# A change to a kernel

A Trainium2 kernel in Tile. Each change is traced through the code before it is run; then its result is given, and at the end why.

## The inputs

From the reference program:

~~~python
D_MODEL = 1024
BATCH = 1
SEQ = 512
DEPTH = 2
MLA_HEADS = 8
MLA_NOPE_DIM = 128
MLA_ROPE_DIM = 64
MLA_V_DIM = 128
MLA_Q_RANK = 384
MLA_KV_RANK = 256
ROPE_THETA = 10000.0
SWA_Q_HEADS = 16
SWA_KV_HEADS = 4
SWA_HEAD_DIM = 64
WINDOW = 128
REL_BUCKETS = 32
REL_MAX_DIST = 128
D_FF = 4 * D_MODEL
BLOCK = 128
LN_EPS = 1e-5
RMS_EPS = 1e-6
kernel_name = 'yoco_mla_swa_sink_t5_deepnorm'
_drawn_inputs = setup_inputs
def setup_inputs(seed: int = 0) -> dict:
    key = jax.random.key(seed)
    ks = jax.random.split(key, 20)
    n_a = DEPTH // 2
    n_b = DEPTH - n_a
    beta = (8 * DEPTH) ** -0.25
    f32 = jnp.float32
    def nrm(k, shape, fan_in, gain=1.0):
        return jax.random.normal(k, shape, f32) * (gain * fan_in ** -0.5)
    in_w = MLA_Q_RANK + MLA_KV_RANK + MLA_ROPE_DIM
    kv_k = nrm(ks[8], (D_MODEL, 1, SWA_KV_HEADS * SWA_HEAD_DIM), D_MODEL)
    kv_v = nrm(ks[9], (D_MODEL, 1, SWA_KV_HEADS * SWA_HEAD_DIM), D_MODEL, beta)
    return {
        'x': jax.random.normal(ks[0], (BATCH, SEQ, D_MODEL), f32),
        'mla_w_in': nrm(ks[1], (n_a, D_MODEL, in_w), D_MODEL),
        'mla_g_q': 1.0 + 0.05 * jax.random.normal(ks[2], (n_a, MLA_Q_RANK), f32),
        'mla_g_kv': 1.0 + 0.05 * jax.random.normal(ks[3], (n_a, MLA_KV_RANK), f32),
        'mla_w_uq': nrm(ks[4], (n_a, MLA_Q_RANK, MLA_HEADS, MLA_NOPE_DIM + MLA_ROPE_DIM), MLA_Q_RANK),
        'mla_w_uk': nrm(ks[5], (n_a, MLA_KV_RANK, MLA_HEADS, MLA_NOPE_DIM), MLA_KV_RANK),
        'mla_w_uv': nrm(ks[6], (n_a, MLA_KV_RANK, MLA_HEADS, MLA_V_DIM), MLA_KV_RANK, beta),
        'mla_w_o': nrm(ks[7], (n_a, MLA_HEADS * MLA_V_DIM, D_MODEL), MLA_HEADS * MLA_V_DIM, beta),
        'kv_w_shared': jnp.concatenate([kv_k, kv_v], axis=1).reshape(D_MODEL, 2 * SWA_KV_HEADS * SWA_HEAD_DIM),
        'swa_w_q': nrm(ks[10], (n_b, D_MODEL, SWA_Q_HEADS * SWA_HEAD_DIM), D_MODEL),
        'swa_sinks': 0.5 * jax.random.normal(ks[11], (n_b, SWA_Q_HEADS), f32),
        'swa_w_o': nrm(ks[12], (n_b, SWA_Q_HEADS * SWA_HEAD_DIM, D_MODEL), SWA_Q_HEADS * SWA_HEAD_DIM, beta),
        'rel_bias': 0.5 * jax.random.normal(ks[13], (REL_BUCKETS, SWA_Q_HEADS), f32),
        'mlp_w_up': nrm(ks[14], (DEPTH, D_MODEL, D_FF), D_MODEL),
        'mlp_w_down': nrm(ks[15], (DEPTH, D_FF, D_MODEL), D_FF, beta),
        'ln_mix_g': 1.0 + 0.05 * jax.random.normal(ks[16], (DEPTH, D_MODEL), f32),
        'ln_mix_b': 0.02 * jax.random.normal(ks[17], (DEPTH, D_MODEL), f32),
        'ln_mlp_g': 1.0 + 0.05 * jax.random.normal(ks[18], (DEPTH, D_MODEL), f32),
        'ln_mlp_b': 0.02 * jax.random.normal(ks[19], (DEPTH, D_MODEL), f32),
    }
def setup_inputs(seed=0):
    import zlib
    import numpy as np
    out = dict(_drawn_inputs(seed))
    spreads = {}
    factors = {'mla_g_q': 8.0, 'mla_g_kv': 8.0, 'mla_w_uk': 2.722, 'swa_sinks': 22.926, 'rel_bias': 4.223}
    for name, (base, spread) in spreads.items():
        noise = np.random.default_rng([zlib.crc32(name.encode()), seed]).standard_normal(out[name].shape)
        drawn = base * np.exp(spread * noise) if base else spread * noise
        out[name] = __import__('jax').numpy.asarray(drawn.astype(out[name].dtype))
    for name, factor in factors.items():
        out[name] = (out[name] * factor).astype(out[name].dtype)
    return out
~~~

## The kernel

This version passes the check below. Parts that the changes do not touch are left out, as marked.

~~~python
import math
from contextlib import ExitStack
import numpy as np
import concourse.bass as bass
from concourse import mybir
F32 = mybir.dt.float32
F32R = mybir.dt.float32r
AF = mybir.ActivationFunctionType
ALU = mybir.AluOpType
PSUM = bass.MemoryType.PSUM
DRAM = bass.MemoryType.DRAM
P = 128
D = 1024
S = 512
NT = S // P
# ... lines 16 to 20 left out
NFF = 4
# ... lines 22 to 24 left out
MLA_SCALE = (NOPE + ROPE) ** -0.5
SWA_SCALE = SHD ** -0.5
NEG = -3.0e38
LN_EPS, RMS_EPS = 1e-5, 1e-6
BANDW = 384
POOL_O, POOL_SO = (0, 2), (0, 1, 2, 6, 7)
# ... lines 31 to 41 stand in the diff
        xp = top.enter_context(tc.tile_pool(name="xp", bufs=1))
        sp = top.enter_context(tc.tile_pool(name="sp", bufs=1))
# ... lines 44 to 49 stand in the diff
            n_names[0] += 1
            return f"{s}_{n_names[0]}"
        def bank(cols=512, tag="mm", bufs=6):
            return ps.tile([P, cols], F32, tag=tag, bufs=bufs, name=nm(tag), padded_shape=[P, 512])
        def tbank():
            return bank(512, "tr", 2)
        def f32(ap):
            return ap.bitcast(F32)
        def split(dst_h, dst_l, src, engine=None, keep=False):
            high = nc.scalar.activation(dst_h, src, AF.Copy)
            if keep:
                pe(high)
            with behind(state.pop("open", None)):
                low = (engine or nc.vector).tensor_sub(dst_l, src, f32(dst_h))
            if pinned[0] and engine is None:
# ... lines 65 to 71 stand in the diff
            for ins in pair or ():
                both.enter_context(tc.issue_after(ins.ins))
            return both
        def pin(ins):
            if pinned[0]:
                pe(ins)
        def group(dst, pairs, first=True, last=True, **kw):
            for i, (st, mv) in enumerate(pairs):
                pe(nc.tensor.matmul(
                    dst, st, mv, start=first and i == 0, stop=last and i == len(pairs) - 1, **kw
                ))
        def three(sh, sl, mh, ml):
            return [(sh, mh), (sh, ml), (sl, mh)]
        stream, off_ring, later, preloads = [], [], [], []
        fetchers, at_hand, fetched = {}, {}, set()
        def tiles_of_weights(aside=None):
            if aside:
                return aside()
            wh = wp.tile([P, 1024], F32R, tag="wh", bufs=4, name=nm("wh"))
            wl = wp.tile([P, 1024], F32R, tag="wl", bufs=4, name=nm("wl"))
            return wh, wl
        def raw_tile():
            return wp.tile([P, 1024], F32, tag="raw", bufs=2, name=nm("raw"))
        def queue(name, ap, low=nc.vector, after=None):
            index = len(stream)
            def make(pieces=1, between=None):
                cols = ap.shape[-1]
                raw = at_hand.pop(index) if index in at_hand else raw_tile()
                wh, wl = tiles_of_weights()
# ... lines 101 to 110 left out
            def fetch(raw):
                at_hand[index] = raw
                fetched.add(index)
                pe(nc.sync.dma_start(raw[:, : ap.shape[-1]], ap))
# ... lines 115 to 125 left out
        def queue_seven(name, key, chunk):
# ... lines 127 to 130 left out
                        quads[a] = xp.tile([P, 4, 512], F32, tag="xt", bufs=8, name=nm("wq"))
                    elif (key, a) == ("U", "b"):
                        quads[a] = gp.tile([P, 4, 512], F32, tag="gb", bufs=1, name=nm("wq"))
                    else:
                        quads[a] = mlp_pool[0].tile([P, 4, 512], F32, tag="quad" + a, bufs=1, name=nm("wq"))
# ... lines 136 to 177 left out
            def alone(jp, aside=None):
                raw = raw_tile()
                pe(nc.sync.dma_start(raw.rearrange("p (a b) -> p a b", a=2), chunk(1, 0, jp)))
                wh, wl = tiles_of_weights(aside)
# ... lines 182 to 184 left out
            of = {
                1: lambda jp, aside=None: loaded("a", jp, (0, 0), 0, 1, aside=aside),
                5: lambda jp: grown("a", jp, 1, 1),
                6: lambda jp: grown("a", jp, 1, 0),
                4: lambda jp: grown("a", jp),
                2: alone,
                3: lambda jp: loaded("b", jp, (1, 1), 0, 1),
                7: lambda jp: grown("b", jp),
            }
            def add(n, asides=(None, None)):
                for jp, aside in enumerate(asides):
                    make = (lambda jp=jp, aside=aside: of[n](jp, aside)) if aside else (lambda jp=jp: of[n](jp))
                    stream.append((name, make))
                    off_ring.append(aside is not None)
# ... lines 199 to 205 stand in the diff
        for kp in range(4):
            queue("w_kv", io["w_kv"][kp])
        for kp in range(4):
            queue("w_q", io["w_q"][kp])
        queue("w_uv", io["w_uv"][0])
        queue("w_h", io["w_h"][0])
        queue("w_qr", io["w_qr"][0], nc.gpsimd)
        queue("w_qr", io["w_qr"][1][:, 0:512], nc.gpsimd)
        second_head = len(stream)
        for h in range(1, H):
            if h == 4:
                queue("w_uv", io["w_uv"][1])
            queue("w_h", io["w_h"][h], nc.gpsimd, {1: "cq", 2: "q", 3: "qr"}.get(h))
# ... lines 219 to 243 stand in the diff
        first_v = len(stream)
        for half_ in range(2):
            queue("w_v", io["w_v"][half_], after="norm")
        for m in range(8):
            queue("w_sq", io["w_sq"][m], nc.gpsimd if m > 1 else nc.vector)
        first_so = len(stream)
        for c in range(8):
            queue("w_so", io["w_so"][c], nc.gpsimd if c in POOL_SO else nc.vector, "sinks" if c == 3 else None)
        mlp_stream(1)
        ready = {}
        state = {"next": 0, "at": 0, "hold": 0}
# ... lines 255 to 258 left out
        def prepare(n):
            state["hold"] += n
            while state["next"] < state["hold"]:
                prep(state["next"])
                state["next"] += 1
        def weights(name):
# ... lines 265 to 272 left out
            got, wh, wl = ready.pop(i)
# ... lines 274 to 276 left out
            hs = [xp.tile([P, 4, S], F32R, tag="xt", bufs=8, name=nm("xth")) for _ in range(2)]
            ls = [xp.tile([P, 4, S], F32R, tag="xt", bufs=8, name=nm("xtl")) for _ in range(2)]
            return hs, ls
        class Feat:
            def __init__(self):
                self.hs, self.ls = xt_pair()
# ... lines 283 to 286 left out
            def turn(self, t):
                turn_tokens(t, self)
# ... lines 289 to 294 left out
        xraw = [xp.tile([P, 4, S], F32, tag="xt", bufs=8, name=nm("xraw")) for _ in range(2)]
# ... lines 296 to 321 left out
        spare = [xp.tile([P, 2, 1024], F32, tag="xt", bufs=8, name=nm("spare")) for _ in range(2)]
        prep(1, 2, lambda j: load_x(2 + j, 1))
        for kp in range(2, 4):
# ... lines 325 to 332 left out
        ident = cp.tile([P, P], F32, name="ident")
# ... lines 334 to 354 left out
        xs = [None] * NT
        def load_gb(which, l):
            if which == "mix":
                gb = [mlp_pool[0].tile([P, D], F32, tag=tag, bufs=1, name=nm("gb")) for tag in ("a12", "a22")]
            else:
                both = gp.tile([P, 2, D], F32, tag="gb", bufs=1, name=nm("gb"))
                gb = [both[:, 0, :], both[:, 1, :]]
            for to, of in zip(gb, "gb"):
                pe(nc.sync.dma_start(to, io[f"ln_{which}_{of}"][l].partition_broadcast(P)))
            return gb
        def last_tokens(gb):
            mp = mlp_pool[0]
            minus, diag = [mp.tile([P, P], F32, name=nm(name)) for name in ("minus", "diag")]
# ... lines 368 to 388 stand in the diff
            stats[t] = None
            r = rsqrt_of(mv[:, 1:2])
            while t == 0 and later:
# ... lines 392 to 401 stand in the diff
                pt = tbank().rearrange("p (a b) -> p a b", a=4)
                for a in range(4):
                    k = n * 4 + a
                    pe(nc.tensor.transpose(pt[:, a, :], xs[t][:, k * P : (k + 1) * P], ident))
                dst.last = split(dst.hs[n][:, :, tk], dst.ls[n][:, :, tk], pt)
        class Pair:
            def __init__(self, hs, ls):
                self.hs, self.ls = hs, ls
            def h(self, k, cols):
                return self.hs[k // 4][:, k % 4, cols]
            def l(self, k, cols):
                return self.ls[k // 4][:, k % 4, cols]
        class TokMajor:
            def __init__(self, src, evac, name):
                self.src, self.evac, self.name = src, evac, name
                self.w, self.b, self.done = [], {}, set()
            def group(self, b, t, kp, w, cols=slice(0, 512)):
                tk = slice(t * P, (t + 1) * P)
                wh, wl = w
                for kk in range(2):
                    k, c = 2 * kp + kk, slice(kk * 512 + cols.start, kk * 512 + cols.stop)
                    group(b, three(self.src.h(k, tk), self.src.l(k, tk), wh[:, c], wl[:, c]), k == 0, k == 7)
            def part(self, t, kp):
# ... lines 425 to 430 left out
                if kp == 3:
                    self.evac(t, slice(0, 512), self.b[t])
            def finish(self, gb=None, dst=None, early=None, gb_at=None):
                for kp in range(4):
                    for t in range(NT):
                        if (t, kp) not in self.done:
                            self.part(t, kp)
                    if kp == gb_at:
                        gb = gb()
                if gb is not None:
                    ws = [weights(self.name) for _ in range(4)]
# ... lines 442 to 470 stand in the diff
                    bs = [bank() for _ in range(NT)]
                    for kp in range(4):
                        w = weights(self.name)
                        for t in range(NT):
                            self.group(bs[t], t, kp, w)
                    for t in range(NT):
                        self.evac(t, slice(512, D), bs[t])
        def run_steps(units, ahead, scores, turn, mix, fill, per, lag, rest):
            total = sum(f[0] for f in fill)
# ... lines 480 to 501 left out
        def count(t, c):
            n = 256 if t == NT - 1 else 512
            if stats[t] is None:
                stats[t] = sp.tile([P, D // n, 6], F32, tag="bn", bufs=4, name=nm("bn"), padded_shape=[P, 4, 6])
            for i in range(c.start // n, c.stop // n):
                pin(nc.vector.bn_stats(stats[t][:, i, :], xs[t][:, i * n : (i + 1) * n]))
                if i == 0:
                    m2 = stats[t][:, 0, 2:3]
                    pin(nc.vector.tensor_scalar(m2, m2, LN_EPS * D, None, ALU.add))
        def add_scaled(t, c, b):
            pin(nc.vector.scalar_tensor_tensor(xs[t][:, c], xs[t][:, c], ALPHA, b, ALU.mult, ALU.add))
        def add_plain(t, c, b):
            nc.vector.tensor_add(xs[t][:, c], b, xs[t][:, c])
# ... lines 515 to 517 left out
        def add_last(t, c, b):
            add_plain(t, c, b)
            count(t, c)
        def feat_major(src, w, dst, cols=slice(0, S), ks=range(KD)):
# ... lines 522 to 548 left out
            def __init__(self, mp):
                self.mp = mp
            def scratch(self):
                return self.mp.tile([P, 4, 256], F32, tag="uv", bufs=3, name=nm("uv"))
            def sum(self, n, a11, a12, a21, a22):
                if n == 5:
                    self.a = self.scratch()
                    nc.vector.tensor_sub(self.a, a21, a22)
                    return self.a
                if n == 3:
                    nc.vector.tensor_sub(self.a, self.a, a11)
                    self.b = self.scratch()
                    nc.vector.tensor_add(self.b, a12, self.a)
                    return self.b
                if n == 7:
                    nc.vector.tensor_sub(self.b, a11, a21)
                    return self.b
                return {1: a11, 2: a12, 4: a22, 6: self.a if n == 6 else None}[n]
        class XFactors(Factors):
            def __init__(self, mp):
                super().__init__(mp)
                self.tiles = {}
                self.xf = [None] * 2
# ... lines 572 to 575 left out
                    self.tiles[tile] = xp.tile([P, 2, 4, 256], F32R, tag="xt", bufs=8, name=nm(("xth", "xtl")[p]))
                return self.tiles[tile][:, at[1]]
            def turn(self, t):
# ... lines 579 to 584 left out
                    self.xf[half_] = self.mp.tile([P, 2, 4, 256], F32R, tag="fac", bufs=3, name=nm("xf"))
# ... lines 586 to 605 left out
                if t == NT - 1:
                    for i in (1, 0):
                        tk = slice(i * P, (i + 1) * P)
                        if i == 0:
                            with tc.issue_after(self.low[1].ins):
                                nc.vector.tensor_add(self.b[:, :, tk], self.b[:, :, tk], self.a[:, :, tk])
                        state["s4"] = split(self.part(3, 0)[:, :, tk], self.part(3, 1)[:, :, tk], self.b[:, :, tk], keep=True)
                    state["hold"] = len(stream)
            def rest(self):
                a11, _, a21, a22 = [f32(self.xf[i][:, n]) for i in range(2) for n in range(2)]
                with behind(state["last"]):
                    state["s2", 0] = (nc.vector.tensor_sub(self.a, self.a, a11),)
                    state["s2", 1] = split(self.part(6, 0), self.part(6, 1), self.a)
# ... lines 619 to 625 stand in the diff
            def take(t, c, b):
                nc.vector.tensor_sub(xs[t][:, c], xs[t][:, c], b)
            class Block:
                def __init__(self, q):
                    self.q = q
                    self.g = {}
                    self.banks = {}
                    self.down = Factors(mp)
                    self.fac = {}
                def bank(self, key, i):
                    if (key, i) not in self.banks:
                        self.banks[key, i] = tbank() if key == ("U", 6) else bank()
                    return self.banks[key, i]
# ... lines 639 to 642 left out
                def up(self, n):
# ... lines 644 to 647 left out
                    key = {3: 3}.get(n) or own_bank[n]
                    for j in range(4):
                        b = self.bank(("U", key), j // 2)
                        wh, wl = w[j // 2]
# ... lines 652 to 663 left out
                def up_out(self, n, i):
                    pairs = slice(2 * i, 2 * i + 2)
                    of = lambda key: self.banks[("U", key), i].rearrange("p (a b) -> p a b", a=2)
                    done = None
                    first = state.get("first") if self.q == 0 and n in (7, 4) else None
# ... lines 669 to 677 left out
                    elif n == 6:
# ... lines 679 to 681 left out
                        nc.vector.tensor_sub(self.v[:, pairs], of(5), self.u[:, pairs])
                        done = "a11"
                        nc.vector.tensor_add(self.quarter(done)[:, pairs], of(3), self.v[:, pairs])
                    elif n == 7:
                        done = "a21"
                        nc.vector.tensor_sub(self.quarter(done)[:, pairs], self.v[:, pairs], of(7))
                    elif n == 4:
                        done = "a22"
                        with behind(first if i == 1 else None):
                            nc.vector.tensor_add(self.quarter(done)[:, pairs], of(7), self.u[:, pairs])
                    if done and i == 1:
# ... lines 693 to 742 stand in the diff
                        nc.vector.tensor_copy(u2[t], b)
                    elif n in (1, 6):
                        nc.vector.tensor_add(u2[t], b, u2[t])
                    elif n == 2:
                        add(t, lows, b)
                    elif n == 5:
                        add(2 + t, highs, b)
                    elif n == 3:
                        add(t, highs, b)
                    elif n == 7:
# ... lines 753 to 803 stand in the diff
            const = mp.tile([P, C_ALL], F32, name="const")
            with tc.issue_after(small.ins):
                nc.sync.dma_start(const, io["const"])
            cmask = const[:, C_MASK : C_MASK + 512]
            causal = mp.tile([P, P], F32, name="causal")
            cos = const[:, C_COS : C_COS + 256].rearrange("p (t d) -> p t d", t=NT)
# ... lines 810 to 816 left out
            cq.append(mp.tile([P, 2, S], F32R, name="cq2"))
            qrot = [xtok.tile([P, 2, 512], F32, tag="x", bufs=NT, name=nm("qrot")) for _ in range(2)]
            def load_x_tokens():
                for t in range(NT):
                    xs[t] = xtok.tile([P, D], F32, tag="x", bufs=NT, name=nm("x"))
# ... lines 822 to 925 left out
                v_h.append(xp.tile([P, NT, S], F32R, tag="xt", bufs=8, name=nm("vh")))
                v_l.append(xp.tile([P, NT, S], F32R, tag="xt", bufs=8, name=nm("vl")))
# ... lines 928 to 990 left out
            oh = [xp.tile([P, 4, S], F32R, tag="xt", bufs=8, name=nm("oh")) for _ in range(2)]
            ol = [xp.tile([P, 4, S], F32R, tag="xt", bufs=8, name=nm("ol")) for _ in range(2)]
# ... lines 993 to 1067 left out
            def values_first():
                w1.append(weights("w_uv"))
                values_in()
            fill = []
            for h in range(2, H):
                if h == 4:
                    fill.append((0, 99, -9, values_first))
                    for t in range(NT):
                        fill.append((1.3, 17, -9, lambda t=t: values(w1[0], t)))
                fill.append((1.3, 4 * h - AHEAD_S - 1, -9, lambda h=h: head_keys(h)))
# ... lines 1078 to 1083 stand in the diff
                for kp in range(3):
                    fill.append((1.3, 99, max(8 * kp + 10, 29 * t), lambda t=t, kp=kp: proj.part(t, kp)))
                    if t == kp == 0:
                        fill.append((0, 99, 17, preloads[0]))
            head_keys(1)
            pair_rotary(0)
            state["hold"] = hold
            head_queries(1)
            run_steps([(h, i) for h in range(H) for i in range(NT)], AHEAD_S, scores, turn, mix, fill, NT, 2,
                      [lambda kp=kp: proj.part(2, kp) for kp in range(2)])
# ... lines 1094 to 1096 left out
                fetchers[i + j](room[:, j, :])
        fetch_two(first_o + 6, gp.tile([P, 2, 1024], F32, tag="gb", bufs=1, name=nm("raw2")))
        gb = lambda: load_gb("mix", 0)
        x2 = Feat()
        with tc.tile_pool(name="mlp0", bufs=1) as mp:
            mlp_pool[0] = mp
# ... lines 1103 to 1109 stand in the diff
            kll = [mp.tile([P, S], F32R, name=nm("skl")) for _ in range(SKVH)]
            def keys(m, cols, b):
                sides = [(2 * m + a, own, to) for a, own in enumerate((lo, hi)) for to in (lo, hi)]
                for j, own, to in sides:
                    nc.scalar.activation(khh[j][to, cols], b[own, :], AF.Copy)
                for j, own, to in sides:
                    nc.vector.tensor_sub(kll[j][to, cols], b[own, :], f32(khh[j][own, cols]))
            vv, dv = [mp.tile([P, NT - 1, SKVH, P], F32R, name=nm("vv")) for _ in range(2)]
# ... lines 1118 to 1120 left out
            def values(t, half_):
# ... lines 1122 to 1125 left out
                tk = slice(t * P, (t + 1) * P)
                for k in range(4 * half_, 4 * half_ + 4):
                    wh, wl = wv[half_]
# ... lines 1129 to 1149 left out
            oh = [xp.tile([P, 4, S], F32R, tag="xt", bufs=8, name=nm("oh")) for _ in range(2)]
            ol = [xp.tile([P, 4, S], F32R, tag="xt", bufs=8, name=nm("ol")) for _ in range(2)]
# ... lines 1152 to 1223 left out
            def turn(h, _):
                m, a = h // 2, h % 2
                p = ps_of[h]
                if a == 0:
                    whole = mp.tile([P, 2, NT, 2, P], F32R, tag="pt", bufs=2, name=nm("pt"))
                    if m % 2:
                        part = mp.tile([P, 2, NT - 1, 2, P], F32R, tag="pm", bufs=1, name=nm("pm"))
                    else:
                        part = gp.tile([P, 2, NT, 2, P], F32R, tag="gb", bufs=1, name=nm("pm"))[:, :, 1:]
                    pts[m] = whole, part
                whole, part = [z[:, :, :, a, :] for z in pts[m]]
                pt = tbank().rearrange("p (a b) -> p a b", a=NT)
                for n in range(NT):
                    pe(nc.tensor.transpose(pt[:, n, :], p[:, n, :], ident))
                split(whole[:, 0], whole[:, 1], pt)
                own = tri[:, None, None, :].broadcast_to([P, 2, NT - 1, P])
                with behind((muls[h + 1],) if h + 1 < SQH else None):
                    nc.gpsimd.tensor_mul(part, f32(whole[:, :, 1:]), own)
# ... lines 1242 to 1292 left out
            for t, kp, u in ((0, 0, 11), (0, 1, 12), (1, 0, 14), (1, 1, 14), (2, 0, 14), (2, 1, 14), (0, 2, 15), (1, 2, 16), (2, 2, 16)):
# ... lines 1294 to 1297 left out
                if (t, kp) == (1, 0):
                    fill.append((0, 13, 13, lambda: fetch_two(
                        first_so + 6, xp.tile([P, 2, 1024], F32, tag="xt", bufs=8, name=nm("raw2"))
# ... lines 1301 to 1303 left out
            begin(
                x2, ["w_k"] * 2, [lambda cols, b, m=m: keys(m, cols, b) for m in range(2)],
# ... lines 1306 to 1308 left out
                for part in range(2):
                    queries(m, part)
            run_steps([(h, 0) for h in range(SQH)], AHEAD_B, scores, turn, mix, fill, 2, 2, [])
        gb = lambda: load_gb("mix", 1)
        with tc.tile_pool(name="mlp1", bufs=1) as mp:
            mlp_pool[0] = mp
# ... lines 1315 to 1321 stand in the diff
    c[:, C_MASK + 384 : C_MASK + 512] = np.where(i[None, :] <= i[:, None], 0.0, NEG).astype(np.float32)
    half = ROPE // 2
    inv = np.float32(10000.0) ** (-np.arange(half, dtype=np.float32) / np.float32(half))
    ang = np.arange(S, dtype=np.float32)[:, None] * inv.astype(np.float32)[None, :]
    co, si = np.cos(ang.astype(np.float64)), np.sin(ang.astype(np.float64))
# ... lines 1327 to 1369 left out
    up, down = a["mlp_w_up"], a["mlp_w_down"]
# ... lines 1371 to 1403 left out
    arrays, io = {}, {}
# ... lines 1405 to 1407 left out
        io[name] = nc.dram_tensor(f"in_{name}", v.shape, F32, kind="ExternalInput").ap()
# ... lines 1409 to 1413 left out
~~~

## The check

Each version is built for the chip and then run in the instruction-level simulator with its race detector on. The run must end, and the outputs must be finite and agree with the reference within bounds. A version can fail by a data race, a semaphore race, a deadlock, NaN or inf, wrong values, a read of memory that it has not written, or a refusal by the build. The simulator fills memory that was never written with NaN and refuses most reads of bytes that still belong to an earlier tile. Tile gives a tile its slot at its first write; tiles of one tag take their slots in the order in which the code first writes them, while other ready work may be reordered; a deadlock over slots is found when the kernel is built.

## Change 1, to the kernel above

~~~diff
--- before.py
+++ after.py
@@ -31,11 +31,11 @@
 WARM = 9
 ON_POOL = ("w_h", "w_o", "w_sq", "w_so")
 STEPS = "U'1 D5 U'2 D3 U'5 D6 D7 U'3 D4 U'6 U'7 U'4 D'1 D'2"
-FIRST_STEPS, LAST_STEPS = "U'1 U'2 U'5 U'3 U'6 U'7 U'4 D'1 D'2", "D5 D3 D6 D7 D4"
+FIRST_STEPS, LAST_STEPS = "U'1 U'2 U'5 U'3 U'6 U'7 U'4 D'1 D'2", "U'1 D5 U'2 D3 U'5 D6 D7 U'3 D4 U'6 U'7 U'4"
 AHEAD_S, AHEAD_B = 3, 2
 C_MASK, C_COS, C_SIN = 0, 512, 768
 C_ALL = 1024
-def build(tc, nc, io, out):
+def build(tc, core, io, out):
     with ExitStack() as top:
         cp = top.enter_context(tc.tile_pool(name="cp", bufs=1))
         wp = top.enter_context(tc.tile_pool(name="wp", bufs=1))
@@ -44,6 +44,20 @@
         xtok = top.enter_context(tc.tile_pool(name="xtok", bufs=1))
         ps = top.enter_context(tc.tile_pool(name="ps", bufs=1, space=PSUM))
         dr = top.enter_context(tc.tile_pool(name="dr", bufs=1, space=DRAM))
+        in_order = [False]
+        class Ordered:
+            def __init__(self, engine):
+                self.engine = engine
+            def __getattr__(self, name):
+                f = getattr(self.engine, name)
+                if not in_order[0]:
+                    return f
+                return lambda *args, **kw: tc.keep_in_program_order(f(*args, **kw))
+        class Engines:
+            vector, scalar, gpsimd = Ordered(core.vector), Ordered(core.scalar), Ordered(core.gpsimd)
+            def __getattr__(self, name):
+                return getattr(core, name)
+        nc = Engines()
         n_names = [0]
         lo, hi = slice(0, 64), slice(64, 128)
         def nm(s):
@@ -65,7 +79,8 @@
                 pe(low)
             return high, low
         def pe(ins):
-            tc.keep_in_program_order(ins)
+            if not (in_order[0] and ins.ins.engine in (mybir.EngineType.DVE, mybir.EngineType.Activation, mybir.EngineType.Pool)):
+                tc.keep_in_program_order(ins)
         pinned = [False]
         def behind(pair):
             both = ExitStack()
@@ -199,7 +214,7 @@
             add.preload = preload
             return add
         def steps_of():
-            rows = [(-1, FIRST_STEPS)] + [(q, STEPS) for q in range(NFF - 1)] + [(NFF - 1, LAST_STEPS)]
+            rows = [(-1, FIRST_STEPS)] + [(q, STEPS) for q in range(NFF - 2)] + [(NFF - 2, LAST_STEPS)]
             for q, row in rows:
                 for x in row.split():
                     yield x[0], q + ("'" in x), int(x[-1])
@@ -219,25 +234,26 @@
         first_o = len(stream)
         for c in range(8):
             queue("w_o", io["w_o"][c], nc.gpsimd if c in POOL_O else nc.vector, "q" if c in POOL_O else "ex" if c == 3 else None)
-        holds = []
+        holds, ends = [], []
+        def down(l, q):
+            return lambda r, c, jp: io["down"][l, q * 8 + 4 * c + 2 * (1 - r) + jp].rearrange(
+                "p (a b) -> p a b", a=2
+            )
         def mlp_stream(l):
             holds.append(len(stream) + 2)
             def up(q):
                 return lambda r, c, jp: io["up"][
                     l, q * 8 + 4 * c + 2 * jp : q * 8 + 4 * c + 2 * jp + 2, :, r * 512 : (r + 1) * 512
                 ].rearrange("c p x -> p c x")
-            def down(q):
-                return lambda r, c, jp: io["down"][l, q * 8 + 4 * c + 2 * (1 - r) + jp].rearrange(
-                    "p (a b) -> p a b", a=2
-                )
             add = {("U", q): queue_seven("up", "U", up(q)) for q in range(NFF)}
-            add |= {("D", q): queue_seven("down", "D", down(q)) for q in range(NFF)}
+            add |= {("D", q): queue_seven("down", "D", down(l, q)) for q in range(NFF - 1)}
             preloads.append(add["U", 0].preload)
             for i, (which, q, n) in enumerate(steps_of()):
                 if i < 2:
                     add[which, q](n, [lambda j=2 * i + jp: aside_of(j) for jp in range(2)])
                 else:
                     add[which, q](n)
+            ends.append(len(stream))
         mlp_stream(0)
         for m in range(2):
             queue("w_k", io["w_k"][m])
@@ -368,21 +384,26 @@
             nc.gpsimd.tensor_scalar(minus, ident, -1.0, None, ALU.mult)
             xg = mp.tile([P, 512], F32, name=nm("xg"))
             nc.gpsimd.tensor_mul(xg, xs[NT - 1][:, 512:D], gb[0][:, 512:D])
-            return minus, diag, xg, bank()
+            return minus, diag, xg, [bank(256) for _ in range(2)]
         def last_norm(gb, minus, diag, xg, b):
             x = xs[NT - 1]
-            pe(nc.tensor.matmul(b, ident, xg, start=True, stop=False))
+            for i in range(2):
+                pe(nc.tensor.matmul(b[i], ident, xg[:, i * 256 : (i + 1) * 256], start=True, stop=False))
             mv = sp.tile([P, 2], F32, tag="mv", bufs=4, name=nm("mv"))
             nc.vector.bn_aggr(mv, stats[NT - 1])
             r = rsqrt_of(mv[:, 1:2])
             nc.scalar.activation(diag, minus, AF.Copy, scale=mv[:, 0:1])
-            pe(nc.tensor.matmul(b, diag, gb[0][:, 512:D], start=False, stop=True))
-            late = slice(0, 512)
-            nc.vector.scalar_tensor_tensor(x[:, late], x[:, late], mv[:, 0:1], gb[0][:, late], ALU.subtract, ALU.mult)
-            for c, src in ((late, x[:, late]), (slice(512, 768), b[:, 0:256]), (slice(768, D), b[:, 256:512])):
-                pin(nc.vector.scalar_tensor_tensor(x[:, c], src, r, gb[1][:, c], ALU.mult, ALU.add))
+            lows, early, late = slice(0, 512), slice(512, 768), slice(768, D)
+            for c, to in zip((early, late), b):
+                pe(nc.tensor.matmul(to, diag, gb[0][:, c], start=False, stop=True))
+            nc.vector.scalar_tensor_tensor(x[:, lows], x[:, lows], mv[:, 0:1], gb[0][:, lows], ALU.subtract, ALU.mult)
+            nc.scalar.activation(x[:, early], b[0], AF.Copy, scale=r)
+            nc.gpsimd.tensor_add(x[:, early], x[:, early], gb[1][:, early])
+            for c, src in ((lows, x[:, lows]), (late, b[1])):
+                nc.vector.scalar_tensor_tensor(x[:, c], src, r, gb[1][:, c], ALU.mult, ALU.add)
                 nc.sync.dma_start(out[(NT - 1) * P : NT * P, c], x[:, c])
-        def layer_norm(t, gb, dst):
+            nc.scalar.dma_start(out[(NT - 1) * P : NT * P, early], x[:, early])
+        def layer_norm(t, gb, dst=None, last=False):
             x = xs[t]
             mv = sp.tile([P, 2], F32, tag="mv", bufs=4, name=nm("mv"))
             pin(nc.vector.bn_aggr(mv, stats[t]))
@@ -392,10 +413,14 @@
                 with behind((state["rs"],)):
                     later.pop(0)()
             pin(nc.vector.scalar_tensor_tensor(x, x, mv[:, 0:1], gb[0], ALU.subtract, ALU.mult))
+            if last:
+                nc.scalar.activation(x, x, AF.Copy, scale=r)
+                nc.gpsimd.tensor_add(x, x, gb[1])
+                if dst is None:
+                    pe(nc.sync.dma_start(out[t * P : (t + 1) * P, :], x))
+                return
             state["norm"] = nc.vector.scalar_tensor_tensor(x, x, r, gb[1], ALU.mult, ALU.add)
             pin(state["norm"])
-            if dst is None:
-                nc.sync.dma_start(out[t * P : (t + 1) * P, :], x)
         def turn_tokens(t, dst):
             tk = slice(t * P, (t + 1) * P)
             for n in range(2):
@@ -442,29 +467,17 @@
                     if callable(gb):
                         gb = gb()
                     for t in range(NT):
-                        end = dst is None and t == NT - 1
-                        n = 2 if end else 1
-                        if end:
-                            parts = last_tokens(gb)
-                        for i in range(n):
-                            c = slice(i * 512 // n, (i + 1) * 512 // n)
-                            b = bank(512 // n)
-                            for kp in range(4):
-                                self.group(b, t, kp, ws[kp], c)
-                            pinned[0] = early
-                            with tc.high_priority():
-                                self.evac(t, slice(512 + c.start, 512 + c.stop), b)
-                            pinned[0] = False
-                        pinned[0] = early
+                        b = bank()
+                        for kp in range(4):
+                            self.group(b, t, kp, ws[kp])
+                        pinned[0] = True
                         with tc.high_priority():
-                            if end:
-                                last_norm(gb, *parts)
-                            else:
-                                layer_norm(t, gb, dst)
-                        if early:
-                            prepare(early[t])
+                            self.evac(t, slice(512, D), b)
+                        with tc.high_priority():
+                            layer_norm(t, gb, dst)
+                        prepare(early[t])
                         pinned[0] = False
-                        if dst is not None and t in (1, 2):
+                        if t in (1, 2):
                             with tc.high_priority():
                                 dst.turn(t - 1)
                 else:
@@ -619,7 +632,7 @@
                     nc.vector.tensor_sub(self.b, a11, a21)
                     split(self.part(7, 0), self.part(7, 1), self.b)
                     split(self.part(4, 0), self.part(4, 1), a22)
-        def mlp(src, gb, dst, mp):
+        def mlp(src, gb, dst, mp, layer):
             u2 = [mp.tile([P, 512], F32, name=nm("u2")) for _ in range(2)]
             lows, highs = slice(0, 512), slice(512, D)
             own_bank = {1: 1, 2: 1, 5: 5, 7: 7, 4: 7, 6: 6}
@@ -693,50 +706,30 @@
                         with behind(first):
                             nc.scalar.activation(self.g[done], self.g[done], AF.Relu)
                             nc.scalar.activation(self.g[done], self.g[done], AF.Square)
-                def factor(self, n, quad=False):
-                    if quad:
-                        f = mp.tile([P, 2, 4, 256], F32R, tag="quada", bufs=1, name=nm("fac"))
-                    else:
-                        f = mp.tile([P, 2, 4, 256], F32R, tag="fac", bufs=3, name=nm("fac"))
+                def factor(self, n):
+                    f = mp.tile([P, 2, 4, 256], F32R, tag="fac", bufs=3, name=nm("fac"))
                     g = [self.g.get(a) for a in ("a11", "a12", "a21", "a22")]
-                    pair = split(f[:, 0], f[:, 1], g[2] if n == 0 else self.down.sum(n, *g))
+                    pair = split(f[:, 0], f[:, 1], self.down.sum(n, *g))
                     if (self.q, n) == (0, 1):
                         state["f1"] = state["first"] = pair
                     self.fac[n] = f
                 def down_(self, n):
                     w = [weights("down") for _ in range(2)]
                     f = self.fac.pop(n)
-                    last = self.q == NFF - 1
-                    key = {3: 5}.get(n) or (1 if last and n in (6, 7, 4) else own_bank[n])
+                    key = {3: 5}.get(n) or own_bank[n]
                     for t in range(2):
-                        tk = slice(t * P, (t + 1) * P)
                         b = self.bank(("D", key), t)
-                        end = last and dst is None and (n, t) == (4, 1)
-                        if end:
-                            add_plain(2 + t, lows, b)
-                            parts = last_tokens(self.gb)
-                        for i in range(2 if end else 1):
-                            cols = slice(i * 256, i * 256 + 256) if end else lows
-                            if end:
-                                b = bank(256)
-                            for m in range(4):
-                                wh, wl = w[m // 2]
-                                c = slice(m % 2 * 512 + cols.start, m % 2 * 512 + cols.stop)
-                                group(
-                                    b, three(f[:, 0, m, tk], f[:, 1, m, tk], wh[:, c], wl[:, c]),
-                                    (end or n not in (2, 3, 4) and not (last and n in (6, 7))) and m == 0, m == 3,
-                                    skip_group_check=True,
-                                )
-                            if end:
-                                with tc.high_priority():
-                                    add_last(2 + t, cols, b)
-                        if end:
-                            with tc.high_priority():
-                                last_norm(self.gb, *parts)
-                        elif last:
-                            self.last_out(n, t, b)
-                        else:
-                            self.down_out(n, t, b)
+                        self.product(b, f, t, w, n not in (2, 3, 4))
+                        self.down_out(n, t, b)
+                def product(self, b, f, t, w, first, cols=slice(0, 512)):
+                    tk = slice(t * P, (t + 1) * P)
+                    for m in range(4):
+                        wh, wl = w[m // 2]
+                        c = slice(m % 2 * 512 + cols.start, m % 2 * 512 + cols.stop)
+                        group(
+                            b, three(f[:, 0, m, tk], f[:, 1, m, tk], wh[:, c], wl[:, c]), first and m == 0, m == 3,
+                            skip_group_check=True,
+                        )
                 def down_out(self, n, t, b):
                     add = add_scaled if self.q == 0 else add_plain
                     if n == 1 and self.q == 0:
@@ -753,51 +746,162 @@
                         take(2 + t, highs, b)
                     elif n == 4:
                         add(2 + t, lows, b)
-                def last_out(self, n, t, b):
-                    if n == 1:
-                        nc.vector.tensor_add(u2[t], b, u2[t])
-                    elif n == 2:
-                        add_last(t, lows, b)
-                        nc.scalar.activation(b, u2[t], AF.Copy)
-                    elif n == 5:
+            class LastBlock(Block):
+                def __init__(self, q):
+                    super().__init__(q)
+                    self.w = {n: [] for n in range(1, 8)}
+                    self.raw = {}
+                    self.chunk = down(layer, q)
+                def fetch(self, n):
+                    if n == 4:
+                        of = [sums[layer, jp].rearrange("p (a b) -> p a b", a=2) for jp in range(2)]
+                    else:
+                        of = [self.chunk(*{1: (0, 0), 2: (1, 0), 3: (1, 1)}[n], jp) for jp in range(2)]
+                    if n in (2, 4):
+                        self.raw[n] = [raw_tile().rearrange("p (a b) -> p a b", a=2) for _ in range(2)]
+                    else:
+                        quad = mp.tile([P, 4, 512], F32, tag={1: "quada", 3: "quadb"}[n], bufs=1, name=nm("wq"))
+                        for m in {1: (1, 5, 6), 3: (3, 7)}[n]:
+                            self.raw[m] = [quad[:, 2 * jp : 2 * jp + 2] for jp in range(2)]
+                    for jp in range(2):
+                        pe(nc.sync.dma_start(self.raw[n][jp], of[jp]))
+                def grow(self, n, r, c):
+                    for jp in range(2):
+                        nc.gpsimd.dma_start(self.raw[n][jp], self.chunk(r, c, jp), accum_op=ALU.add)
+                def split(self, n, engine):
+                    for jp in range(2):
+                        if n in (5, 3):
+                            wh, wl = tiles_of_weights()
+                        else:
+                            pair = xp.tile([P, 2, 1024], F32R, tag="xt", bufs=8, name=nm("wx"))
+                            wh, wl = pair[:, 0], pair[:, 1]
+                        split(wh, wl, self.raw[n][jp].rearrange("p a b -> p (a b)"), engine)
+                        self.w[n].append((wh, wl))
+                def fill_bank(self, key, t, src):
+                    nc.scalar.activation(self.bank(("D", key), t), src, AF.Copy)
+                def times(self, n, t, key):
+                    b = self.bank(("D", key), t)
+                    self.product(b, self.fac[n], t, self.w[n], False)
+                    return b
+                def before(self):
+                    state["hold"] = ends[layer]
+                    self.fetch(1)
+                    self.fetch(2)
+                    self.fetch(3)
+                    self.factor(2)
+                    self.split(1, nc.vector)
+                    for t in range(2):
+                        nc.gpsimd.tensor_sub(xs[t][:, lows], xs[t][:, lows], u2[t])
+                        nc.gpsimd.tensor_sub(xs[2 + t][:, highs], xs[2 + t][:, highs], xs[t][:, highs])
+                    self.grow(5, 0, 1)
+                    self.split(2, nc.gpsimd)
+                    self.fetch(4)
+                def start(self):
+                    self.split(5, nc.gpsimd)
+                    self.grow(6, 1, 1)
+                    for key, src in ((1, u2), (2, [xs[t][:, lows] for t in range(2)])):
+                        for t in range(2):
+                            self.fill_bank(key, t, src[t])
+                def rest(self, gb):
+                    gb = gb()
+                    self.split(3, nc.gpsimd)
+                    b = self.times(1, 0, 1)
+                    self.factor(5)
+                    nc.scalar.activation(u2[0], b, AF.Copy)
+                    self.grow(7, 0, 1)
+                    b = self.times(1, 1, 1)
+                    nc.scalar.activation(u2[1], b, AF.Copy)
+                    self.split(4, nc.gpsimd)
+                    self.factor(3)
+                    for t in range(2):
+                        self.fill_bank(5, t, xs[t][:, highs])
+                    for t in range(2):
+                        b = self.times(2, t, 2)
+                        nc.vector.tensor_add(xs[t][:, lows], b, u2[t])
+                        count(t, lows)
+                    self.factor(6)
+                    self.split(6, nc.gpsimd)
+                    for t in range(2):
+                        b = self.times(5, t, 5)
                         add_plain(2 + t, highs, b)
-                    elif n == 3:
-                        add_plain(t, highs, b)
-                    elif n == 6:
-                        with tc.high_priority():
-                            take(t, highs, b)
-                            count(t, highs)
-                            layer_norm(t, self.gb, dst)
-                    elif n == 7:
+                    self.factor(7)
+                    self.split(7, nc.gpsimd)
+                    end = dst is None
+                    self.fill_bank(4, 0, xs[2][:, lows])
+                    ends = [bank(256) for _ in range(2)] if end else [self.bank(("D", 4), 1)]
+                    n = len(ends)
+                    cols = [slice(i * 512 // n, (i + 1) * 512 // n) for i in range(n)]
+                    for c, b in zip(cols, ends):
+                        nc.scalar.activation(b, xs[3][:, c], AF.Copy)
+                    for t in range(2):
+                        b = self.times(3, t, 5)
+                        nc.scalar.activation(xs[t][:, highs], b, AF.Copy)
+                    self.factor(4)
+                    if not end:
+                        state["hold"] = first_v
+                        prepare(0)
+                    for t in range(2):
+                        b = self.times(6, t, 1)
+                        take(t, highs, b)
+                        count(t, highs)
+                        layer_norm(t, gb, dst, True)
+                    for t in range(2):
+                        b = self.times(7, t, 1)
+                        nc.scalar.activation(u2[t], b, AF.Copy)
                         take(2 + t, highs, b)
                         count(2 + t, highs)
-                        if dst is not None:
-                            with tc.high_priority():
-                                dst.turn(t)
-                    elif n == 4:
-                        with tc.high_priority():
-                            add_last(2 + t, lows, b)
-                            layer_norm(2 + t, self.gb, dst)
-            blocks = [Block(q) for q in range(NFF)]
+                        if t == 0:
+                            b = self.times(4, 0, 4)
+                            nc.vector.tensor_add(xs[2][:, lows], b, u2[0])
+                            count(2, lows)
+                            layer_norm(2, gb, dst, True)
+                        if not end:
+                            dst.turn(t)
+                    if end:
+                        parts = last_tokens(gb)
+                    for c, b in zip(cols, ends):
+                        self.product(b, self.fac[4], 1, self.w[4], False, c)
+                        nc.vector.tensor_add(xs[3][:, c], b, u2[1][:, c])
+                        count(3, c)
+                    if end:
+                        last_norm(gb, *parts)
+                    else:
+                        layer_norm(3, gb, dst, True)
+                        prepare(1)
+            blocks = [(LastBlock if q == NFF - 1 else Block)(q) for q in range(NFF)]
+            last = blocks[NFF - 1]
             steps = list(steps_of())
             at = {}
             for i, (which, q, n) in enumerate(steps):
                 if which == "D":
                     i_q = steps.index(("U", q, {1: 6, 2: 2}.get(n, 4)))
-                    i_last = steps.index(("U", q + 1, {2: 2, 3: 2}.get(n, 6))) - 1 if q < NFF - 1 else len(steps)
+                    i_last = steps.index(("U", q + 1, {2: 2, 3: 2}.get(n, 6))) - 1
                     at.setdefault(i_q if (q, n) == (0, 1) else max(min(i - 2, i_last), i_q), []).append((q, n))
             for i, (which, q, n) in enumerate(steps):
+                if (which, q, n) == ("U", NFF - 1, 4):
+                    last.start()
                 if which == "U":
                     blocks[q].up(n)
                 else:
                     blocks[q].down_(n)
-                    if (q, n) == (NFF - 1, 2):
-                        blocks[q].gb = gb()
-                        if dst is not None:
-                            state["hold"] = first_v
-                            prepare(0)
+                if (which, q, n) == ("D", NFF - 2, 4):
+                    in_order[0] = True
+                    last.before()
+                if (which, q, n) == ("U", NFF - 1, 6):
+                    last.factor(1)
                 for q_, n_ in sorted(at.get(i, ()), key=lambda x: [y[2] for y in steps if y[0] == "D" and y[1] == x[0]].index(x[1])):
                     blocks[q_].factor(n_)
+            last.rest(gb)
+            in_order[0] = False
+        sums = {(l, jp): dr.tile([P, 1024], F32, name=nm("sums")) for l in range(2) for jp in range(2)}
+        def sum_quarters(l, i):
+            r, c = ((0, 0), (0, 1), (1, 1), (1, 0))[i]
+            for jp in range(2):
+                to, of = sums[l, jp].rearrange("p (a b) -> p a b", a=2), down(l, NFF - 1)(r, c, jp)
+                if i == 0:
+                    pe(nc.sync.dma_start(to, of))
+                else:
+                    nc.gpsimd.dma_start(to, of, accum_op=ALU.add)
         ed = dr.tile([SQH, BANDW], F32, name="ed")
         band = dr.tile([SQH, P, 256], F32, name="band")
         with tc.tile_pool(name="mla", bufs=1) as mp:
@@ -1078,6 +1182,9 @@
                 if h % 2 == 0:
                     fill.append((0.9, 4 * h - AHEAD_S - 1, -9, lambda h=h: pair_rotary(h // 2)))
                 fill.append((2.0, 4 * h - AHEAD_S - 1, -9, lambda h=h: head_queries(h)))
+                if h < 6:
+                    for l in range(2):
+                        fill.append((0, 99, -9, lambda l=l, i=h - 2: sum_quarters(l, i)))
             fill.append((0, 99, -9, fetch_next))
             fill.append((0, 99, -9, load_x_tokens))
             for t in range(2):
@@ -1103,7 +1210,7 @@
             state["hold"] = holds[0]
             x1 = XFactors(mp)
             proj.finish(gb, x1, (0, 2, 0, 2), 1)
-            mlp(x1, lambda: load_gb("mlp", 0), x2, mp)
+            mlp(x1, lambda: load_gb("mlp", 0), x2, mp, 0)
         mlp_pool[0] = None
         with tc.tile_pool(name="swa", bufs=1) as mp:
             khh = [mp.tile([P, S], F32R, name=nm("skh")) for _ in range(SKVH)]
@@ -1315,7 +1422,7 @@
             state["hold"] = holds[1]
             x3 = XFactors(mp)
             proj.finish(gb, x3, (0, 2, 0, 2))
-            mlp(x3, lambda: load_gb("mlp", 1), None, mp)
+            mlp(x3, lambda: load_gb("mlp", 1), None, mp, 1)
 def _const_block():
     c = np.zeros((P, C_ALL), np.float32)
     i = np.arange(P)
~~~

### Trace

1. Diff in order.
- Constants: `LAST_STEPS` now holds the whole U row of quarter 3 and the D5, D3, D6, D7, D4 of quarter 2.
- `build(tc, core, ...)`: wrapper `nc = Engines()`; while `in_order[0]` is set, every vector, scalar and gpsimd instruction goes through `tc.keep_in_program_order`.
- `pe`: skips instructions that are already kept.
- `steps_of`, `mlp_stream`: quarter 3's D leaves the stream; `ends` records the stream length per layer.
- `last_tokens`, `last_norm`: two `bank(256)` instead of one `bank()`; the last normalisation is divided over ACT, Pool and DVE.
- `layer_norm`: a `last` form with an ACT scale and a Pool add.
- `finish`: the path without `dst` goes.
- `Block`: `factor` loses `quad`; the matmuls move to `product`.
- `LastBlock`: new; tags quada, quadb, raw, wh, wl, xt, fac, mm; accumulating DMAs; ACT fills of PSUM.
- `sums`, `sum_quarters`: DRAM tiles filled in the first attention phase.

2. Step generator. The rows are (-1, FIRST), (0, STEPS), (1, STEPS), (2, LAST). FIRST gives U0 and D0 steps 1, 2; row 1 ends with D2 steps 1, 2; row 2 gives U3 1..4 and D2 5, 3, 6, 7, 4. No D3 appears, and `range(NFF - 1)` queues D0 to D2 only. Every `i_last` lookup of `("U", q + 1, ...)` has q at most 2, so it exists. The stream and the consumers agree.

3. Names. In `LastBlock.split` the inner call `split(wh, wl, ...)` finds the outer function, since a method does not see class names. `ends[layer]` in `before` is the outer list, while `rest` has its own local `ends`. `self.chunk = down(layer, q)` finds the function now defined beside `holds`. `sums` is assigned in `build` before `mlp` is called. What `keep_in_program_order` returns is not printed; `split` in the new block uses its results only where `keep` or `pinned[0]` is set, and neither is here.

4. Factors of the last block. `factor(2)` runs after U3 and needs a12, available after U2 by the table `{1: 6, 2: 2}`. `factor(1)` follows `up(6)`, which writes a11. `rest` follows U4 and takes 5, 3, 6, 7, 4, the order in which `sum` builds `self.a` and `self.b`. Tag fac has 3 slots: {2, 1, 5}, then 3 replaces 1 after `times(1, 1, 1)`, 6 replaces 2, 7 replaces 5, 4 replaces 3. Each replaced factor's matmuls stand earlier in the code. This fits.

5. Does accumulating with `first=False` onto an ACT-filled bank add? The Trainium skill's PSUM page says ACT writes leave has_written alone, and a matmul without first_mm adds only where the bit is set. The preceding users of the mm slots inside this MLP are U groups covering both 256-column halves and D groups of 512 columns on 128 partitions. The flags for the U halves are in omitted lines (652 onward), but U2 accumulates onto U1's bank over both halves, which needs those bits set. On the printed lines the bits are set and the fill is added to.

6. DMA accumulation. `grow` uses gpsimd, which the skill's DMA page requires for an accumulate. `grow(5)` follows `split(1)`, which reads the same quad; `grow(6)` follows `split(5)`. These are tile accesses that Tile tracks, and `sum_quarters` works on tracked DRAM tiles, i = 0 to 3 in order. GpSimd's new compute touches xs, gb, u2, raw and weight tiles, all SBUF; none is PSUM.

7. xt slots, 8 in all. Weights 1 and 2 take four early; whether the x factors leave four free then depends on omitted lines 572-575. Later, in layer 0, `dst.turn(0)` needs four for `Feat`. Live then are weights 4 (two) and 7 (two), while 2 and 6 are spent: four remain. Exactly enough.

8. mm banks: `bank(cols=512, tag="mm", bufs=6)`, with `padded_shape=[P, 512]`, so a 256-column tile also takes a whole slot. Counting live tiles by hand for the new block:
- `start`: keys 1 and 2, two tiles each, = 4; U7/U4's key 7 holds two more = 6. Fits.
- After U4 the key 7 pair is released.
- `fill_bank(5, t, xs[t][:, highs])`: key 5 takes two; 1, 2 and 5 = 6. Fits.
- `times(2, t, 2)` and the DVE add end key 2; live = 1 (two), 5 (two).
- `times(5, t, 5)` leaves key 5 live, because `times(3, t, 5)` accumulates on the same tiles later.
- `fill_bank(4, 0, ...)`: live = 5.
- Layer 0: `ends = [self.bank(("D", 4), 1)]`, one more = 6. Fits.
- Layer 1: `ends = [bank(256) for _ in range(2)]`, two more = 7 against 6 slots.

9. Can a slot come free in time in layer 1? The fills are `for c, b in zip(cols, ends): nc.scalar.activation(b, xs[3][:, c], AF.Copy)`. The first takes the sixth slot. The second needs one of these released:
- key 1, two tiles: last read after `times(7, t, 1)`, further down.
- key 5, two tiles: last read by `nc.scalar.activation(xs[t][:, highs], b, AF.Copy)` after `times(3, t, 5)`, just below.
- key 4 and `ends[0]`: still to be multiplied onto at the end.
The earliest candidate is key 5 tile 0, whose release needs that ACT copy. ACT is the engine of the blocked fill too, and the copy stands after the fill in the code.

10. Could the scheduler move the copy ahead of the fill? `in_order[0] = True` is set after D(2, 4) and cleared only after `last.rest(gb)`. Both instructions go through `Ordered(core.scalar)`, hence through `tc.keep_in_program_order`. The fill waits for a slot, the slot waits for the copy, and the copy waits for the fill. The key 1 path closes likewise: its last readers on ACT, `activation(u2[t], b)`, also come after the fill. Could the tr tag lend a slot? `tbank` has its own tag, and `self.bank` uses it only for `("U", 6)`. The cycle stands on every schedule, and layer 1 always has `dst is None`.

11. Remaining places. `last_tokens` takes two more mm banks, by which time keys 1 and 5 would be spent. In `last_norm` the `diag` matmuls add to banks started by `ident` with `start=True`, one bank per half, so neither clears the other's bits. Raw slots: `fetch(4)` follows `split(2)`, the reader of the earlier pair. No second fault appears.

12. Weighing. Layer 0 balances at exactly six mm banks; layer 1 asks for a seventh while ACT is held to program order, and the instruction that would release a bank is behind the one that waits. That is certain on the printed lines, and slot deadlocks are found when the kernel is built, ahead of any numerical result. The uncertain parts (x factor grouping in xt, the return value of the ordering call) are weaker and rest on unseen lines. The forecast is a deadlock at build time over tag mm in the second MLP.

Verdict before the run: it deadlocks (chance of passing: 6 in 100).

### Result

The version deadlocked.

~~~text
DeadlockException: Deadlock detected!
Tile mm_1541_9875 (needed by I-9877, InstActivation from kernel.py::55) is waiting for a slot of tag 'mm' of pool 'ps' (bufs=6); all of that tag's slots are held by mm_1513_9674, mm_1514_9676, mm_1529_9791, mm_1530_9793, mm_1539_9872, mm_1540_9874.
If the tiles on a line above must be live at the same time, raise bufs= for their tag or give some of them another tag.
  line 1517, in kernel: with _tile.TileContext(nc, schedule_with_timeline_sim=True) as tc:
~~~

## Trying a fix

Steps 8 to 10 found it. mm_1541_9875 is the second `ends` bank; the holders are keys 1 (1513, 1514), 5 (1529, 1530) and 4 (1539) and `ends[0]` (1540). Moving the fills below the `times(3, t, 5)` copies frees key 5 first and keeps program order.

~~~diff
--- before.py
+++ after.py
@@ -832,9 +832,9 @@
                     n = len(ends)
                     cols = [slice(i * 512 // n, (i + 1) * 512 // n) for i in range(n)]
-                    for c, b in zip(cols, ends):
-                        nc.scalar.activation(b, xs[3][:, c], AF.Copy)
                     for t in range(2):
                         b = self.times(3, t, 5)
                         nc.scalar.activation(xs[t][:, highs], b, AF.Copy)
+                    for c, b in zip(cols, ends):
+                        nc.scalar.activation(b, xs[3][:, c], AF.Copy)
                     self.factor(4)
                     if not end:
~~~

At the moved fills key 1 holds two banks, key 4 one and `ends` two: five of six. The copies and products of step 3 need none of the new banks, and `xs[3][:, lows]` is not written in between. Once key 1 is spent, `last_norm` finds its two banks. The remaining risk is a fault the build stop hid, such as wrong values where a fill lands on a bank whose bits an omitted U line left clear. Chance of passing: 77 in 100.

The patched version passed the check.

The run confirms that the order of ACT work closed the cycle, and that no fault hidden by the build stop fails the check; no chip ran the patched version. The patch cures the fault. It gives up the chance to fill the `ends` banks before the step 3 copies, in the first MLP too, where six tiles fit.

## Why change 1 failed

The deciding rule comes from the code and the check's text. A tile gets its slot at its first write, and an instruction that waits for a slot holds back all that is kept behind it on its engine. Neither the read that frees the slot nor anything that this read depends on may therefore be kept behind that write.

Before the change, the two 256-column end banks were taken only at step 4 of the last quarter, each just before its products. The step 3 sums in key 5 had been read by then. No early ACT fill claimed an end bank, and `in_order` did not exist.

On a chip. The build stops while the instructions are being ordered, so no program exists and nothing reaches a chip.

The trace in hindsight. The forecast was right. Steps 8 to 10 decided it, and they hold: the message agrees with their count of seven tiles against six slots and with the releasing copy held behind the blocked fill.

Step 5 rested on the left-out flags of the U matmuls, step 7 on the left-out x factors, and step 3 left open what the ordering call returns. The run of the patched version met no fault from these. The bank fills, the accumulating DMAs of step 6 into the 1024-column `sums` tiles and the split `last_norm` came through it as well.

To carry over. When a change pins an engine to program order and adds tiles to a tag, count the live tiles at each first write in every variant of the branch. Where the slots are full, check that the read that releases one is not kept behind the write that waits for it, on that engine or through something the read depends on.
